# A change to a kernel

A Trainium2 kernel in raw Bass. Each change is traced through the code before it is run; then its result is given, and at the end why.

## The inputs

From the reference program:

~~~python
D_MODEL = 1024
BATCH = 1
SEQ = 1024
DEPTH = 1
HEAD_DIM_A = 128
KV_HEADS_A = 4
DILATED_GROUPS = ((128, 1), (512, 4), (2048, 16))
N_GROUPS_A = len(DILATED_GROUPS)
Q_HEADS_A = KV_HEADS_A * N_GROUPS_A
ROPE_THETA = 10000.0
GLA_HEADS = 4
GLA_DK = D_MODEL // 2 // GLA_HEADS
GLA_DV = D_MODEL // GLA_HEADS
GLA_LOWRANK = 16
GLA_GATE_TEMP = 16.0
GLA_CHUNK = 64
D_FF = -(-8 * D_MODEL // (3 * 256)) * 256
EPS = 1e-6
W_QA = Q_HEADS_A * HEAD_DIM_A
W_KA = KV_HEADS_A * HEAD_DIM_A
W_VA = KV_HEADS_A * HEAD_DIM_A
W_QB = GLA_HEADS * GLA_DK
W_KB = GLA_HEADS * GLA_DK
W_VB = GLA_HEADS * GLA_DV
W_RB = GLA_HEADS * GLA_DV
IN_SPLITS = (W_QA, W_KA, W_VA, W_QB, W_KB, W_VB, W_RB, GLA_LOWRANK, D_MODEL, D_MODEL)
D_IN = sum(IN_SPLITS)
D_OUT_A = W_VA
D_OUT_B = W_VB
kernel_name = "hybrid_dilated_attn_gla_swiglu"
_drawn_inputs = setup_inputs
def setup_inputs(seed: int = 0) -> dict:
    key = jax.random.key(seed)
    ks = jax.random.split(key, 20)
    f32 = jnp.float32
    def nrm(k, shape, scale):
        return jax.random.normal(k, shape, f32) * scale
    L = DEPTH
    return {
        "x": jax.random.normal(ks[0], (BATCH, SEQ, D_MODEL), f32),
        "positions": jax.random.randint(ks[1], (BATCH, 1), 0, 4096, dtype=jnp.int32)
                     + jnp.arange(SEQ, dtype=jnp.int32)[None, :],
        "norm1": 1.0 + nrm(ks[2], (L, D_MODEL), 0.05),
        "w_in": nrm(ks[3], (L, D_MODEL, D_IN), D_MODEL ** -0.5),
        "qn_a": 1.0 + nrm(ks[4], (L, HEAD_DIM_A), 0.05),
        "kn_a": 1.0 + nrm(ks[5], (L, HEAD_DIM_A), 0.05),
        "w_a_up": nrm(ks[6], (L, GLA_LOWRANK, W_KB), GLA_LOWRANK ** -0.5),
        "b_a": nrm(ks[7], (L, W_KB), 0.1),
        "gn_b": 1.0 + nrm(ks[8], (L, GLA_DV), 0.05),
        "w_proj_a": nrm(ks[9], (L, D_OUT_A, D_MODEL), D_OUT_A ** -0.5),
        "w_proj_b": nrm(ks[10], (L, D_OUT_B, D_MODEL), D_OUT_B ** -0.5),
        "w_out": nrm(ks[11], (L, D_MODEL, D_MODEL), 0.5 * D_MODEL ** -0.5),
        "norm2": 1.0 + nrm(ks[12], (L, D_MODEL), 0.05),
        "w_ffn_gate": nrm(ks[13], (L, D_MODEL, D_FF), D_MODEL ** -0.5),
        "w_ffn_up": nrm(ks[14], (L, D_MODEL, D_FF), D_MODEL ** -0.5),
        "w_ffn_down": nrm(ks[15], (L, D_FF, D_MODEL), 0.5 * D_FF ** -0.5),
    }
def setup_inputs(seed=0):
    import zlib
    import numpy as np
    out = dict(_drawn_inputs(seed))
    spreads = {}
    factors = {'norm1': 3.051,
     'qn_a': 8.0,
     'kn_a': 8.0,
     'w_a_up': 3.306,
     'b_a': 7.563,
     'gn_b': 7.083,
     'norm2': 2.828}
    for name, (base, spread) in spreads.items():
        noise = np.random.default_rng([zlib.crc32(name.encode()), seed]).standard_normal(out[name].shape)
        drawn = base * np.exp(spread * noise) if base else spread * noise
        out[name] = __import__('jax').numpy.asarray(drawn.astype(out[name].dtype))
    for name, factor in factors.items():
        out[name] = (out[name] * factor).astype(out[name].dtype)
    return out
~~~

## The kernel

This version passes the check below. Parts that the changes do not touch are left out, as marked.

~~~python
from contextlib import ExitStack
import concourse.bass as bass
from concourse import mybir
F32 = mybir.dt.float32
F32R = mybir.dt.float32r
I32 = mybir.dt.int32
ALU = mybir.AluOpType
ACT = mybir.ActivationFunctionType
AX = mybir.AxisListType
P = 128
HALF = 512
NEG = -1.0e30
# ... lines 13 to 18 left out
def decoder_layer(nc, x_d, pos_d, norm1_d, w_in_d, qn_d, kn_d, w_up_d, b_a_d, gn_d, w_pa_d, w_pb_d,
                  w_out_d, norm2_d, w_fg_d, w_fu_d, w_fd_d, inv_freq_d, out_d):
    S, D = x_d.shape[1], x_d.shape[2]
    NT = S // P
    NK = D // P
    FF = w_fg_d.shape[2]
    LR = w_up_d.shape[1]
    H = 4
    NG = 3
    DV = gn_d.shape[1]
    W_Q, W_KV, W_B = NG * H * P, H * P, H * P
    C_K = W_Q
    C_V = C_K + W_KV
    C_QB = C_V + W_KV
    C_KB = C_QB + W_B
    C_VB = C_KB + W_B
    C_RB = C_VB + H * DV
    C_AB = C_RB + H * DV
# ... lines 37 to 40 left out
    assert S == 1024 and D == 1024 and DV == 256 and C_G + 2 * D == w_in_d.shape[2]
    TA, TB, TC = 9, 6, 6
    A0, B0, C0 = 0, H * TA, H * (TA + TB)
# ... lines 44 to 59 left out
    gate_d = nc.dram_tensor("gate_scratch", (2 * NK, P, S), F32).ap()
# ... lines 61 to 68 left out
    def sem(name):
        return ctx.enter_context(nc.semaphore(name))
    def on(stack):
        def sb(name, shape, dt=F32):
            return stack.enter_context(nc.sbuf_tensor(name, shape, dt))
        return sb
    sb = on(ctx)
    ident = sb("ident", [P, P])
    small = sb("small", [P, 128])
    front = ExitStack()
    sb = on(front)
    act_hi = sb("act_hi", [P, NK, S], F32R)
    act_lo = sb("act_lo", [P, NK, S], F32R)
    w_raw = sb("w_raw", [P, 3, 1024])
    w_hi = sb("w_hi", [P, 3, 1024], F32R)
    w_lo = sb("w_lo", [P, 3, 1024], F32R)
# ... lines 85 to 95 left out
        sb = on(mem)
# ... lines 97 to 123 left out
    with ExitStack() as mem:
        sb = on(mem)
# ... lines 126 to 135 left out
        ab_raw = sb("ab_raw", [P, NK, LR])
        ab_w = sb("ab_w", [P, NK, 2 * LR], F32R)
# ... lines 138 to 140 left out
    with ExitStack() as mem:
        sb = on(mem)
# ... lines 143 to 147 left out
        state = sb("state", [P, 2, DV])
        obn = sb("obn", [P, 2, DV])
        osq = sb("osq", [P, DV])
        sb("rest_of_wb", [P, NG * S + NU * P - 4 * S - 5 * DV])
        vtok = sb("vtok", [P, NT, DV])
        att = sb("att", [P, NT, P])
        khat = sb("khat", [P, NT, P])
        qh = sb("qh", [P, S])
# ... lines 156 to 162 stand in the diff
        qf = sb("qf", [P, S])
        lvm = sb("lvm", [P, LV, P])
    with ExitStack() as mem:
        sb = on(mem)
        hold3 = sb("hold3", [P, to_tail])
        stage = sb("stage", [P, 4, S])
    with ExitStack() as mem:
        sb = on(mem)
# ... lines 171 to 183 left out
    wout = at(2 * NK * S + 9 * S + 2 * S // 4 + S + to_tail + 4 * S, "wout", [P, 4, 2, 1024], F32R)
# ... lines 185 to 193 left out
    with ExitStack() as mem:
        sb = on(mem)
        ca = sb("ca", [P, 6, 2, 4, HALF], F32R)
        p1b = sb("p1b", [P, 2, HALF])
        wr = sb("wr", [P, 2, NK, 2 * P])
# ... lines 199 to 202 left out
        ps = sb("ps", [P, 2, 2, HALF])
# ... lines 204 to 208 left out
        sb = on(mem)
# ... lines 210 to 218 left out
    bank = [ctx.enter_context(nc.psum_tensor(f"bank{i}", [P, HALF], F32)) for i in range(5)]
    lvl_ps = ctx.enter_context(nc.psum_tensor("lvl_ps", [P, 2, HALF], F32))
    bank7 = ctx.enter_context(nc.psum_tensor("bank7", [P, HALF], F32))
    banks = [*(b[:, :] for b in bank), lvl_ps[:, 0, :], lvl_ps[:, 1, :], bank7[:, :]]
    s_ps, pt_ps, o_ps = banks[2], banks[3], banks[4]
    score_ps = [banks[2], banks[7]]
    x_ps = [banks[5], banks[6]]
    ok_ps = banks[7]
    bank3 = banks[3]
    phase_end = sem("phase_end")
    raw_in = [sem(f"raw_in{i}") for i in range(3)]
    hi_done, lo_done = sem("hi_done"), sem("lo_done")
# ... lines 231 to 242 left out
    st_ready, st_evac = sem("st_ready"), sem("st_evac")
# ... lines 244 to 249 left out
    pt_ready, pt_evac, pv_ready, u_done = sem("pt_ready"), sem("pt_evac"), sem("pv_ready"), sem("u_done")
    stat_tr, stat_sbd, stat_out, stat_in = sem("stat_tr"), sem("stat_sbd"), sem("stat_out"), sem("stat_in")
    c_step, c_diff, c_exp, c_wgt = sem("c_step"), sem("c_diff"), sem("c_exp"), sem("c_wgt")
    wgt_out, wb_in, wb_mul, wb_sum, oa_out = (sem(n) for n in ("wgt_out", "wb_in", "wb_mul", "wb_sum", "oa_out"))
# ... lines 254 to 260 stand in the diff
    kv_ready, state_done = sem("kv_ready"), sem("state_done")
    o_sq, o_var, o_rstd, obn_done = sem("o_sq"), sem("o_var"), sem("o_rstd"), sem("obn_done")
    obt_ready, obt_evac, ob_gated, ob_out = sem("obt_ready"), sem("obt_evac"), sem("ob_gated"), sem("ob_out")
    stage_in = [sem(f"stage_in{i}") for i in range(4)]
    stage_hi, stage_lo = sem("stage_hi"), sem("stage_lo")
# ... lines 266 to 293 left out
    F0 = 2 * NK
# ... lines 295 to 304 left out
    def leave_phase(eng):
        eng.drain().then_inc(phase_end, 1)
    JOBS_A = {2: ["v0", "v1"], 3: ["v2", "a0"], 4: ["v3", "a1"], 5: ["v4", "a2", "b0"],
              6: ["v5", "a3", "b1"], 7: ["a4", "b2"], 8: ["a5", "b3", "s0"], 9: ["s1", "a6", "b4"],
# ... lines 309 to 316 stand in the diff
        old = [(j[0], int(j[1:]), h - 1) for j in TAIL_B.get(s, [])] if tail else []
        return old + own if s == 4 else own + old
    def rest_ps(c):
        return banks[4] if c % 2 else banks[7]
# ... lines 321 to 353 left out
    def ab(p_even, j):
        return banks[(0 if p_even else 3) + (0, 0, 2, 1, 2, 1, 1)[j]]
# ... lines 356 to 363 left out
    SETS = (XS, XS, YS, XS, YS, XS, XS)
# ... lines 365 to 367 left out
    def _(sp):
# ... lines 369 to 377 left out
        def free(n):
            sp.wait_ge(lo_done, n - 2)
# ... lines 380 to 387 left out
            free(k)
            load_a(0, k)
        with sp.Fori(1, H) as h:
            for k in range(TA):
# ... lines 392 to 398 stand in the diff
                load(B0 + TB * h + k, k, w_in[:, :, bass.ds(cols[k], P)])
        def load_m(n):
            free(C0 + n)
            if n >= N_MT:
# ... lines 403 to 406 left out
            cols = slice(2 * P * i + P * (k // 2), 2 * P * i + P * (k // 2) + P)
            if k in (0, 2):
                load(0, n, w_pa[:, :, cols], parts=H * P)
            elif k in (1, 3):
# ... lines 411 to 414 left out
            src = oa_d[i] if i < H else ob_d[i - H]
            alone(sp)
            sp.dma_start(stage[:, i % 4, :], src).then_inc(stage_in[i % 4], 16)
        load_m(0)
# ... lines 419 to 425 stand in the diff
        load_m(2)
        sp.wait_ge(ob_out, 16 * (H - 1))
        for i in range(4, N_ST):
            sp.wait_ge(stage_lo, i - 3)
# ... lines 430 to 453 left out
        def ffn_io(i, first=False, last=False):
# ... lines 455 to 457 left out
            elif not last:
# ... lines 459 to 466 left out
            elif not last:
# ... lines 468 to 525 left out
    def _(pool):
        pool.dma_start(gain1, norm1_d[0].rearrange("(kt p) -> p kt", p=P),
                       allow_slow_non_contiguous=True).then_inc(gain_in, 16)
        pool.memset(ident[:, :], 0.0).then_inc(pool_const, 1)
        pool.wait_ge(pool_const, 1)
        pool.affine_select(out=ident[:, :], in_=ident[:, :], compare_op=ALU.not_equal, fill=1.0, base=0,
# ... lines 532 to 536 left out
        def norm_rstd(j, size):
            for i in range(NT // size):
                cols = slice(size * i, size * i + size)
# ... lines 540 to 545 left out
        pool.iota(pari[:, :], pattern=[[1, P]], base=P, channel_multiplier=-1).then_inc(pool_const, 1)
        pool.wait_ge(pool_const, 4)
        pool.affine_select(out=near[:, :], in_=near[:, :], compare_op=ALU.is_ge, fill=NEG, base=0,
# ... lines 549 to 552 left out
        pool.affine_select(out=near[:, :], in_=near[:, :], compare_op=ALU.is_ge, fill=NEG, base=P,
# ... lines 554 to 595 left out
        def merge_weights(h):
# ... lines 597 to 599 left out
            pool.dma_start(wd.rearrange("g c t -> c g t"), e8[:, :, :]).then_inc(wgt_out, 16)
            pool.wait_ge(wgt_out, 16 * h + 16)
# ... lines 602 to 708 left out
        pool.wait_ge(kv_ready, 8 * H)
# ... lines 710 to 791 left out
    def _(act):
        def hi_tile(k, turn, width=1024):
            act.wait_ge(raw_in[slot_of(k)], 16 * turn)
            act.copy(w_hi[:, slot_of(k), 0:width], w_raw[:, slot_of(k), 0:width]).then_inc(hi_done, 1)
        def norm_hi(j, gain):
# ... lines 797 to 805 left out
            for g in range(2 * NK):
                xh, kt = g // NK, g % NK
                if j == 0 and g % 2 == 0 and g < NK:
                    square(4 + g // 2)
                if j == 0 and g == 4:
                    act.wait_ge(ab_in, 16)
                    act.copy(ab_w[:, :, 0:LR], ab_raw[:, :, :]).then_inc(ab_hi_done, 1)
# ... lines 813 to 815 left out
                act.activation(act_hi[:, kt, HALF * xh:HALF * xh + HALF], banks[g % 8], ACT.Copy,
# ... lines 817 to 819 left out
        hi_tile(0, 1)
        hi_tile(1, 1)
# ... lines 822 to 827 left out
        act.copy(ab_t[:, 0:HALF], banks[2][0:2 * LR, :]).then_inc(ab_done, 1)
        act.copy(ab_t[:, HALF:S], banks[3][0:2 * LR, :]).then_inc(ab_done, 1)
# ... lines 830 to 835 left out
        def act_head_a(h, behind):
            for s in range(2 * TA):
                k, xh = s // 2, s % 2
                if xh == 0:
                    act.wait_ge(st_ready, 2 * TA * h + 2 * k)
                    hi_tile(k + 2, 3 * h + (k + 2) // 3 + 1)
                act.wait_ge(st_ready, 2 * TA * h + s + 1)
# ... lines 843 to 845 left out
                elif k <= 4:
# ... lines 847 to 852 left out
                act.copy(dst, banks[xh]).then_inc(st_evac, 1)
                if k > 4:
                    act.wait_ge(st_evac, 2 * TA * h + s + 1)
                    act.dma_start(gate_d[bass.ds(4 * h + k - 5, 1)].rearrange("a p t -> (a p) t")
                                  [:, HALF * xh:HALF * xh + HALF], gbuf[:, xh, :]).then_inc(gate_out[xh], 16)
                for job in JOBS_A.get(s, []):
                    j = int(job[1:])
                    if job[0] == "v":
                        act.wait_ge(vtr_ready, 6 * h + j + 1)
                        act.wait_ge(pv_ready, NB * h)
                        act.copy(vt[:, 4 * j:4 * j + 4, :],
                                 x_ps[X_ORDER.index(job) % 2].rearrange("p (u d) -> p u d", d=P)
                                 ).then_inc(v_evac, 1)
                    elif job[0] == "a":
# ... lines 867 to 871 left out
                    elif job[0] == "b":
                        act.wait_ge(t2_ready, 8 * h + j + 1)
                        act.wait_ge(s_ready, NB * h)
                        act.copy(qk_t[:, j // 2, HALF * (j % 2):HALF * (j % 2) + HALF],
                                 x_ps[X_ORDER.index(job) % 2]).then_inc(t2_evac, 1)
                    else:
                        if 2 <= j < NB + 2:
# ... lines 879 to 888 left out
                            act.copy(o, i_).then_inc(pt_evac, 1)
# ... lines 890 to 902 left out
            act.copy(stat_sb[:, :], pt_ps[0:2 * NU, 0:P]).then_inc(stat_sbd, 1)
# ... lines 904 to 906 left out
        act.wait_ge(gate_out[0], 16 * 2 * NK)
        act.wait_ge(gate_out[1], 16 * 2 * NK)
        leave_phase(act)
        enter_phase(act, 2)
        def act_head(h, tail):
            base = 2 * B0 + 2 * TB * h
            act.wait_ge(z_ready, 2 * h)
            act.wait_ge(z_min, 2 * h)
            act.copy(w_up_h[:, :], w_up[:, bass.ds(P * h, P)]).then_inc(up_copied, 1)
            act.copy(b_a_h[:, :], b_a[:, bass.ds(h, 1)]).then_inc(up_copied, 1)
# ... lines 917 to 926 left out
            def act_e(p):
# ... lines 928 to 932 left out
                if tail:
                    act.wait_ge(kv_ready, 8 * (h - 1) + 2 * p + 2)
                act.activation(t, bcum[:, 2 * P * p:2 * P * p + 2 * P], ACT.Exp,
                               scale=1.0 / TEMP).then_inc(e_done, 1)
                if tail:
                    act.wait_ge(state_done, 8 * (h - 1) + 2 * p + 2)
                act.activation(elast[:, 2 * p:2 * p + 2], bcum[:, 2 * P * p + P - 1:2 * P * p + 2 * P:P],
                               ACT.Exp, scale=1.0 / TEMP).then_inc(el_done, 1)
            for s in range(2 * TB):
# ... lines 942 to 948 stand in the diff
                    act.copy(kf[:, HALF * xh:HALF * xh + HALF], banks[xh]).then_inc(st_evac, 1)
                elif k == 1:
                    act.mul(qf[:, HALF * xh:HALF * xh + HALF], banks[xh], SCALE).then_inc(st_evac, 1)
                else:
# ... lines 953 to 974 stand in the diff
                        act.copy(khat[:, j, :], s_ps[:, P * (j % 4):P * (j % 4) + P]).then_inc(kh_evac, 1)
                    else:
                        (act_m if kind == "m" else act_t)(jh, j)
                if s in E_AFTER:
                    act_e(E_AFTER[s])
                if tail and s == 2:
                    act_silu(h - 1)
                if not tail and s == 1:
                    act_weights(H - 1)
        E_AFTER = {2: 0, 3: 1, 5: 2, 6: 3}
        def act_silu(h):
            act.wait_ge(st_evac, 2 * B0 + 2 * TB * (h + 1))
            act.activation(g_t[:, :, :], g_t[:, :, :], ACT.Silu).then_inc(g_done, 1)
            act.preload_act_table_set("natural_log_exp_and_others")
        def act_square(h, j, ps):
            n = 8 * h + j
            act.wait_ge(kv_ready, n + 1)
            act.wait_ge(o_sq, n)
            act.activation(osq[:, :], ps[:, 0:DV], ACT.Square,
                           accum_out=ost[:, 0, j:j + 1]).then_inc(o_sq, 1)
        def act_normed(h, j, ps):
            act.wait_ge(o_rstd, 8 * h + j + 1)
            act.wait_ge(obt_ready, 8 * h + (j - 1 if j >= 2 else 0))
            act.activation(obn[:, j % 2, :], ps[:, 0:DV], ACT.Copy,
# ... lines 999 to 1002 left out
        def act_t(h, j):
            act.wait_ge(obt_ready, 8 * h + j + 1)
            act.wait_ge(ob_out, 16 * h)
            act.copy(ob_t[:, :, P * j:P * j + P],
                     bank3[:, 0:2 * P].rearrange("p (e t) -> p e t", e=2)).then_inc(obt_evac, 1)
# ... lines 1008 to 1010 left out
        def split_hi(i):
# ... lines 1012 to 1014 left out
            if i == H:
                act.wait_ge(st_ready, 2 * B0 + 2 * TB * H)
# ... lines 1017 to 1022 left out
            dst = oa_hi[:, i, :] if i < H else act_hi[:, i - H, :]
            act.copy(dst, src).then_inc(stage_hi, 1)
# ... lines 1025 to 1042 left out
        hi_tile(2, C0 // 3 + 1)
# ... lines 1044 to 1051 left out
        def hi_y(it, w):
# ... lines 1053 to 1056 left out
            act.copy(y_hi[xh][:, 2 * (it % 2) + f, :], gl[:, xh, 0, :]).then_inc(yhi_done, 1)
        for n, (it, k) in enumerate(MT):
            if n:
                used(n - 1)
                if n + 2 < N_MT:
                    hi_tile((n + 2) % 3, C0 // 3 + (n + 2) // 3 + 1)
            if n == N_MT - 1:
                for kt in range(4):
                    m = N_MT + kt
                    act.wait_ge(raw_in[m % 3], 16 * (C0 // 3 + m // 3 + 1))
                    act.copy(wout[:, kt, 0, :], w_raw[:, m % 3, :]).then_inc(hi_done, 1)
# ... lines 1068 to 1075 left out
        def turned(tt):
            cols = slice(P * (tt % 4), P * (tt % 4) + P)
            for kh, b in enumerate(turn_banks(tt)):
                f = ((f11, f12), (f21, f22))[tt // 4][kh]
                act.wait_ge(nt_ready, F0 + 2 * tt + kh + 1)
                act.copy(f[:, :, cols], banks[b].rearrange("p (kt n) -> p kt n", n=P)).then_inc(nt_hi, 1)
        def a_tile_hi(tt):
            cols = slice(P * tt, P * tt + P)
            act.wait_ge(nt_hi, F0 + 2 * tt + 2)
            act.copy(ca[:, 0, 0, :, cols], f11[:, :, cols]).then_inc(ah_done, 1)
            act.copy(ca[:, 1, 0, :, cols], f12[:, :, cols]).then_inc(ah_done, 1)
        def s1_hi(tt):
            cols = slice(P * (tt - 4), P * (tt - 4) + P)
            act.wait_ge(sum_dve, 2 * (tt - 4) + 1)
            act.copy(ca[:, 2, 0, :, cols], s1f[:, :, :]).then_inc(ah_done, 1)
        def s2_hi(tt):
            cols = slice(P * (tt - 4), P * (tt - 4) + P)
            act.wait_ge(sum_dve, 2 * (tt - 4) + 2)
            act.copy(ca[:, 3, 0, :, cols], s2f[:, :, cols]).then_inc(ah_done, 1)
        def a_hi(j, src):
            for h2 in range(2):
                part = slice(2 * h2, 2 * h2 + 2)
                act.copy(cav(j, 0, part), src[:, part, :]).then_inc(ah_done, 1)
        def w_hi_gu(p, e, j, i):
# ... lines 1100 to 1106 left out
            act.copy(wq_hi[:, w_slot(p, j), :].rearrange("p (kt n) -> p kt n", n=P), src).then_inc(whi_done, 1)
# ... lines 1108 to 1116 left out
        act.wait_ge(lo_done, C0 + N_MT + 4)
# ... lines 1118 to 1138 left out
        act.copy(p1b[:, 0, :], ab(True, 0)).then_inc(p1_done, 1)
# ... lines 1140 to 1143 left out
        act.copy(p1b[:, 1, :], ab(False, 0)).then_inc(p1_done, 1)
# ... lines 1145 to 1180 left out
        def pair_act(p, e, i, last=False):
# ... lines 1182 to 1187 left out
            act.copy(p1b[:, e, :], ab(e == 0, 0)).then_inc(p1_done, 1)
# ... lines 1189 to 1214 left out
        def d_hi(n):
# ... lines 1216 to 1219 left out
            act.copy(wq_hi[:, n % 4, :], rx[:, n % 8, :]).then_inc(whi_done, 1)
# ... lines 1221 to 1226 left out
            act.copy(wq_hi[:, t_slot(n), :], src).then_inc(whi_done, 1)
# ... lines 1228 to 1230 left out
        act.copy(p1b[:, 1, :], ab(False, 0)).then_inc(p1_done, 1)
# ... lines 1232 to 1241 left out
        for n in range(3, NSTEP):
            d_hi(n)
            if n == FK + 1:
                for m in range(4):
                    act.wait_ge(dprod, m + 1)
                    act.copy(pd[:, 0, m, :], banks[XS[m]]).then_inc(p1_done, 1)
    @block.vector
    def _(dve):
        def lo_tile(n, k, width=1024):
            dve.wait_ge(hi_done, n + 1)
            dve.tensor_tensor(w_lo[:, slot_of(k), 0:width], w_raw[:, slot_of(k), 0:width],
                              w_hi[:, slot_of(k), 0:width].bitcast(F32), ALU.subtract).then_inc(lo_done, 1)
# ... lines 1254 to 1322 left out
        def merge_diffs(h):
# ... lines 1324 to 1328 left out
            dve.wait_ge(wgt_out, 16 * h)
# ... lines 1330 to 1342 left out
        def merge_mul(h, g):
# ... lines 1344 to 1348 left out
            elif g == 1:
# ... lines 1350 to 1355 left out
        def dve_head_a(h, behind):
            for s in range(2 * TA):
                k, xh = s // 2, s % 2
                if xh == 0:
                    lo_tile(TA * h + k + 2, k + 2)
                for job in JOBS_A.get(s, []):
                    j = int(job[1:])
                    if job[0] == "a":
                        n = 8 * h + j
                        ps = x_ps[X_ORDER.index(job) % 2].rearrange("p (t d) -> p t d", d=P)
# ... lines 1366 to 1373 left out
                        for i in range(4):
                            dve.scalar_tensor_tensor(out=qg[:, i, :], in0=ps[:, i, :], scalar=qk_st[:, 2, j, i:i + 1],
# ... lines 1376 to 1391 left out
                    elif job[0] == "s":
# ... lines 1393 to 1426 left out
        def dve_head(h, tail):
            def dve_z(xh):
# ... lines 1429 to 1438 left out
                for c in range(4):
                    cols = slice(HALF * xh + P * c, HALF * xh + P * c + P)
                    dve.tensor_tensor_scan(bcum[:, cols], zm[:, P * c:P * c + P], za[:, P * c:P * c + P], 0.0,
                                           ALU.add, ALU.subtract).then_inc(b_done, 1)
            def dve_f(p):
                cols = slice(2 * P * p, 2 * P * p + 2 * P)
                if p == 0:
                    dve.wait_ge(st_evac, 2 * B0 + 2 * TB * h + 3)
                if p == 2:
                    dve.wait_ge(st_evac, 2 * B0 + 2 * TB * h + 4)
# ... lines 1449 to 1461 left out
            def dve_l(c):
# ... lines 1463 to 1470 left out
                if c == 0:
                    dve.wait_ge(kv_ready, 8 * h)
                dve.tensor_reduce(att[:, c, :], lvm[:, :, :].rearrange("p l t -> p t l"), AX.X,
                                  ALU.add).then_inc(att_done, 1)
# ... lines 1475 to 1481 stand in the diff
                    elif kind == "l":
                        if not tail and j == 0:
                            dve.wait_ge(pool_const, 8 + 24)
                        dve_l(j)
                    elif kind == "m":
# ... lines 1487 to 1489 left out
                if tail and s == 4:
                    dve_gate(h - 1)
                if not tail and s == 0:
                    merge_diffs(H - 1)
                if not tail and s == 1:
                    merge_norm(H - 1)
                if not tail and s == 3:
                    merge_mul(H - 1, 0)
                if not tail and s == 4:
# ... lines 1499 to 1501 left out
        def dve_m(h, c, ps):
            n = 8 * h + c
            dve.wait_ge(o_sq, n + 1)
            if c == 0:
                dve.tensor_copy(state[:, 1, :], ps[:, DV:2 * DV]).then_inc(state_done, 1)
            else:
                dve.wait_ge(state_done, n)
                dve.wait_ge(el_done, 4 * h + c // 2 + 1)
                dve.scalar_tensor_tensor(out=state[:, (c + 1) % 2, :], in0=state[:, c % 2, :],
                                         scalar=elast[:, c:c + 1], in1=ps[:, DV:2 * DV],
                                         op0=ALU.mult, op1=ALU.add).then_inc(state_done, 1)
            dve.tensor_scalar(ost[:, 1, c:c + 1], ost[:, 0, c:c + 1], 1.0 / DV, EPS,
                              ALU.mult, ALU.add).then_inc(o_var, 1)
        def dve_gate(h):
            dve.wait_ge(g_done, h + 1)
            for j in range(4):
                e, xh = j // 2, j % 2
                dve.wait_ge(obt_evac, 8 * h + 4 * xh + 4)
# ... lines 1520 to 1526 left out
        def split_lo(i):
            dve.wait_ge(stage_hi, i + 1)
            src = stage[:, i % 4, :] if i < N_ST else ob_t[:, i - N_ST, :]
            hi, lo = (oa_hi[:, i, :], oa_lo[:, i, :]) if i < H else (act_hi[:, i - H, :], act_lo[:, i - H, :])
# ... lines 1531 to 1541 left out
        lo_tile(C0 + 2, 2)
        leave_phase(dve)
        enter_phase(dve, 3)
        def merge(it, w):
# ... lines 1546 to 1550 left out
            dve.tensor_tensor(a, banks[b + xh], a, ALU.mult).then_inc(mix_step, 1)
            dve.tensor_tensor(g, banks[b + 2 + xh], g, ALU.mult).then_inc(mix_step, 1)
# ... lines 1553 to 1557 left out
        def down_add(base, d):
            tt, nh = d // 2, d % 2
            dve.wait_ge(down_ready, base + d + 1)
            t = xk[:, tt, HALF * nh:HALF * nh + HALF]
            if d == 0:
                dve.wait_ge(acc_done, base)
            if base == 0 and d % 8 == 0:
                dve.wait_ge(xk_in[d // 8], 16 * NT // 2)
            dve.tensor_tensor(t, banks[4 + d % 4], t, ALU.add).then_inc(acc_done, 1)
        for n, (it, k) in enumerate(MT):
            if n and k != 4 and n + 2 < N_MT:
                lo_tile(C0 + n + 2, (n + 2) % 3)
            if n == N_MT - 1:
                for kt in range(4):
                    m = N_MT + kt
                    dve.wait_ge(hi_done, C0 + m + 1)
                    dve.tensor_tensor(wout[:, kt, 1, :], w_raw[:, m % 3, :], wout[:, kt, 0, :].bitcast(F32),
                                      ALU.subtract).then_inc(lo_done, 1)
# ... lines 1576 to 1578 left out
            if k == 4:
                for d in range(16):
                    if d == 4:
                        lo_tile(C0 + n + 2, (n + 2) % 3)
# ... lines 1583 to 1591 left out
        def a_tile_lo(tt):
            cols = slice(P * tt, P * tt + P)
# ... lines 1594 to 1597 left out
        def s1_sum(tt):
            cols = slice(P * (tt - 4), P * (tt - 4) + P)
# ... lines 1600 to 1602 left out
        def s1_lo(tt, num):
            cols = slice(P * (tt - 4), P * (tt - 4) + P)
# ... lines 1605 to 1608 left out
        def s2_lo(tt, num):
            cols = slice(P * (tt - 4), P * (tt - 4) + P)
# ... lines 1611 to 1613 left out
        def a_lo(j, src, num):
            for h2 in range(2):
                part = slice(2 * h2, 2 * h2 + 2)
# ... lines 1617 to 1863 left out
    def _(pe):
        def three(ps, lhs_hi, lhs_lo, rhs_hi, rhs_lo, first, last, onto=False):
            pe.matmul(ps, lhs_hi, rhs_hi, start=first, stop=False, skip_group_check=onto)
            pe.matmul(ps, lhs_hi, rhs_lo, start=False, stop=False, skip_group_check=onto)
            return pe.matmul(ps, lhs_lo, rhs_hi, start=False, stop=last, skip_group_check=onto)
        def stream(ps, k, hi, lo, xh, kts=NK, staged=0):
            for kt in range(kts):
                if staged:
                    pe.wait_ge(stage_lo, staged + kt + 1)
                cols = slice(P * kt, P * kt + P)
                t = slice(HALF * xh, HALF * xh + HALF)
                mm = three(ps, w_hi[:, slot_of(k), cols], w_lo[:, slot_of(k), cols],
                           hi[:, kt, t], lo[:, kt, t], kt == 0, kt == kts - 1)
            return mm
        def norm_turn(j, xt):
            for g in range(2 * NK):
                xh, kt = g // NK, g % NK
# ... lines 1881 to 1883 left out
                for i in range(4):
                    tt = 4 * xh + i
                    mm = pe.transpose(banks[g % 8][:, P * i:P * i + P],
                                      xt[:, tt, P * kt:P * kt + P], ident[:, :])
                mm.then_inc(nt_ready, 1)
# ... lines 1889 to 1891 left out
        for xh in range(2):
            pe.wait_ge(nt_lo, 16 if xh else 11)
            t = slice(HALF * xh, HALF * xh + HALF)
            for kt in range(NK):
                pe.matmul(banks[2 + xh][0:2 * LR, :], ab_w[:, kt, :], act_hi[:, kt, t], start=(kt == 0), stop=False)
                mm = pe.matmul(banks[2 + xh][0:2 * LR, :], ab_w[:, kt, :], act_lo[:, kt, t], start=False,
                               stop=(kt == NK - 1))
            mm.then_inc(ab_ready, 1)
        leave_phase(pe)
        def pe_head_a(h, behind):
            def x_bank(job):
# ... lines 1903 to 1905 left out
                else:
                    kind, j = X_ORDER[at - 2][0], int(X_ORDER[at - 2][1:])
                    if kind == "v":
                        pe.wait_ge(v_evac, 6 * h + j + 1)
                    elif kind == "a":
# ... lines 1911 to 1914 left out
            def pe_s(b):
# ... lines 1916 to 1923 left out
                for i in range(2):
# ... lines 1925 to 1929 left out
                    elif g == 1:
# ... lines 1931 to 1934 left out
                    mm = pe.matmul(o if prev else o[:, P:], q, kk, start=True, stop=True)
                mm.then_inc(s_ready, 1)
            def pe_t(b):
# ... lines 1938 to 1941 left out
                for i in range(2):
                    _, _, prev = unit(b, i)
                    for kb in range(0 if prev else 1, 2):
                        at = P * (2 * i + kb)
                        mm = pe.transpose(pt_ps[:, at:at + P], sm[:, b % 3, i, P * kb:P * kb + P], ident[:, :])
                mm.then_inc(pt_ready, 1)
            def pe_pv(b):
# ... lines 1949 to 1952 left out
                for i in range(2):
# ... lines 1954 to 1958 left out
                    mm = pe.matmul(o, vt[:, u, :], pt[:, b % 2, i, 1, :], start=not prev, stop=True)
                mm.then_inc(pv_ready, 1)
            for s in range(2 * TA):
                k, xh = s // 2, s % 2
                if xh == 0:
                    pe.wait_ge(lo_done, TA * h + k + 1)
                if s or behind:
                    pe.wait_ge(st_evac, 2 * TA * h + s - 1)
                stream(banks[xh], k, act_hi, act_lo, xh).then_inc(st_ready, 1)
                for job in JOBS_A.get(s, []):
                    j = int(job[1:])
                    if job[0] == "v":
                        ps = x_bank(job)
                        pe.wait_ge(st_evac, 2 * TA * h + (1 if j == 0 else 2))
                        for i in range(4):
                            u = 4 * j + i
                            mm = pe.transpose(ps[:, P * i:P * i + P], tokens(v_raw[:, :], u // 8, u % 8), ident[:, :])
                        mm.then_inc(vtr_ready, 1)
                    elif job[0] == "a":
                        ps = x_bank(job)
                        pe.wait_ge(st_evac, 2 * TA * h + j + 3)
                        for i in range(4):
                            mm = pe.transpose(ps[:, P * i:P * i + P], qk_raw[:, j % 2, P * i:P * i + P], ident[:, :])
                        mm.then_inc(t1_ready, 1)
                    elif job[0] == "b":
                        ps = x_bank(job)
                        pe.wait_ge(rot_done, 16 * h + 2 * j + 2)
                        for i in range(4):
                            mm = pe.transpose(ps[:, P * i:P * i + P], rot[:, j % 2, i, :], ident[:, :])
                        mm.then_inc(t2_ready, 1)
# ... lines 1989 to 1996 left out
            pe.wait_ge(pt_evac, NB * h + NB)
            alone(pe)
            pe.transpose(pt_ps[0:2 * NU, 0:P], stats[:, :], ident[:, :]).then_inc(stat_tr, 1)
        pe_head_a(0, False)
# ... lines 2001 to 2006 stand in the diff
                after_a = {0: (u_done, NB * H), 4: (neg_max, NB * H), 5: (stat_sbd, H)}
            else:
                after_a = {}
            def pe_z(xh):
                n = 2 * h + xh
                if xh == 0:
                    pe.wait_ge(up_copied, 2 * h + 2)
                pe.wait_ge(z_abs, n)
# ... lines 2015 to 2029 stand in the diff
                pe.wait_ge(f_done, 36 * h + 9 * p + 9)
                if c % 4 == 0:
                    pe.wait_ge(st_evac, base + 3 + c // 4)
                pe.wait_ge(l_mask, 2 * n)
# ... lines 2034 to 2036 left out
                ct = slice(P * c, P * c + P)
                pe.matmul(lvl_ps[:, 1, 3 * P:4 * P], kf[:, ct], qf[:, ct], start=True, stop=True
                          ).then_inc(l_ready, 1)
                pe.wait_ge(kh_evac, 8 * h + c)
                pe.transpose(s_ps[:, P * (c % 4):P * (c % 4) + P], fbuf[:, p % 2, 7, cols], ident[:, :]
# ... lines 2042 to 2051 stand in the diff
                    pe.wait_ge(t2_evac, 8 * H)
# ... lines 2053 to 2060 stand in the diff
                        (pe_m if kind == "m" else pe_t)(jh, j)
        def pe_m(h, c, ps=ok_ps, other=0):
            n = 8 * h + c
# ... lines 2064 to 2070 stand in the diff
            if c:
                pe.matmul(ps[:, 0:DV], qh[:, P * c:P * c + P], state[:, c % 2, :], start=False, stop=True)
            pe.matmul(ps[:, DV:2 * DV], khat[:, c, :], vtok[:, c, :], start=True, stop=True
                      ).then_inc(kv_ready, 1)
# ... lines 2075 to 2081 stand in the diff
        pe_head(0, False)
        with pe.Fori(1, H) as h:
            pe_head(h, True)
        for c in range(4, 8):
            pe_m(H - 1, c, rest_ps(c), 1 if c > 4 else 0)
            if c == 7:
                pe.wait_ge(st_evac, 2 * B0 + 2 * TB * H)
                pe.wait_ge(stage_lo, H)
                pe.wait_ge(lo_done, C0 + 1)
                stream(banks[0], 0, oa_hi, oa_lo, 0, H).then_inc(mix_ready, 1)
# ... lines 2092 to 2094 left out
        def mix(it, f):
            b = mix_base(it, f)
            for k in (2 * f, 2 * f + 1):
                n = n_of[(it, k)]
                pe.wait_ge(lo_done, C0 + n + 1)
                for xh in range(2):
# ... lines 2101 to 2103 left out
                    if k % 2 == 0:
                        if b == 0 and 4 * it + w >= 2:
                            pe.wait_ge(y_done, 4 * it + w - 1)
                        stream(banks[b + xh], n, oa_hi, oa_lo, xh, H).then_inc(mix_ready, 1)
                    else:
                        stream(banks[b + 2 + xh], n, act_hi, act_lo, xh,
                               staged=H if it == 0 and k == 1 and xh == 0 else 0).then_inc(mix_ready, 1)
        def down(it):
            pe.wait_ge(lo_done, C0 + n_of[(it, 5)] + 1)
            for d in range(16):
# ... lines 2114 to 2117 left out
                cols = slice(P * (tt % 4), P * (tt % 4) + P)
                out = slice(HALF * nh, HALF * nh + HALF)
                for kt in range(2):
                    ky, sl = 2 * (it % 2) + kt, (n_of[(it, 4)] + kt) % 3
                    mm = three(banks[4 + d % 4], y_hi[tt // 4][:, ky, cols], y_lo[tt // 4][:, ky, cols],
                               w_hi[:, sl, out], w_lo[:, sl, out], kt == 0, kt == 1)
                mm.then_inc(down_ready, 1)
        def turn(tt):
            pe.wait_ge(xn_done, NT + tt + 1)
            for kh, b in enumerate(turn_banks(tt)):
                for i in range(4):
                    mm = pe.transpose(banks[b][:, P * i:P * i + P],
                                      xn[:, HALF * kh + P * i:HALF * kh + P * i + P], ident[:, :])
                mm.then_inc(nt_ready, 1)
# ... lines 2132 to 2137 left out
        for d in range(16):
# ... lines 2139 to 2142 left out
            cols = slice(P * (tt % 4), P * (tt % 4) + P)
            out = slice(HALF * nh, HALF * nh + HALF)
            for kt in range(4):
                if d == 0:
                    pe.wait_ge(lo_done, C0 + N_MT + kt + 1)
                mm = three(banks[4 + d % 4], y_hi[tt // 4][:, kt, cols], y_lo[tt // 4][:, kt, cols],
                           wout[:, kt, 0, out], wout[:, kt, 1, out], kt == 0, kt == 3)
            mm.then_inc(down_ready, 1)
# ... lines 2151 to 2156 left out
        def product(p, e, j, start=False):
# ... lines 2158 to 2161 left out
            for kt in range(4):
                w, sl = slice(P * kt, P * kt + P), w_slot(p, j)
                mm = three(ps_, wq_hi[:, sl, w], wq_lo[:, sl, w], cav(j, 0, kt), cav(j, 1, kt),
                           j in (0, 2, 3) and kt == 0, kt == 3, onto=j not in (0, 2, 3))
            return mm
# ... lines 2167 to 2206 left out
        for n in range(NSTEP):
            q, kt = n // FK, n % FK
            pe.wait_ge(wlo_done, W0 + 2 * n + 2)
            for m in range(4):
# ... lines 2211 to 2229 left out
                toks = slice(P * m, P * m + P)
                mm = three(banks[SETS[q][m]], wq_hi[:, n % 4, toks], wq_lo[:, n % 4, toks],
                           wq_hi[:, t_slot(n), :], wq_lo[:, t_slot(n), :],
                           q in (0, 2, 3) and kt == 0, kt == FK - 1, onto=q not in (0, 2, 3))
                if kt == FK - 1:
                    mm.then_inc(dprod, 1)
            if kt < FK - 1:
                mm.then_inc(prod, 1)
# ... lines 2238 to 2256 left out
~~~

## The check

Each version is built for the chip and then run in the instruction-level simulator with its race detector on. The run must end, and the outputs must be finite and agree with the reference within bounds. A version can fail by a data race, a semaphore race, a deadlock, NaN or inf, wrong values, a read of memory that it has not written, or a refusal by the build. The simulator fills memory that was never written with NaN and refuses most reads of bytes that still belong to an earlier tile.

## Change 1, to the kernel above

~~~diff
--- before.py
+++ after.py
@@ -156,7 +156,6 @@
         to_tail = LV * P + P + HALF + NG * S + NU * P + NT * DV + 3 * S
         bcum = sb("bcum", [P, S])
         za = sb("za", [P, HALF])
-        raw2 = sb("raw2", [P, 2, HALF])
         dbuf = sb("dbuf", [P, 8, 2 * P])
         fbuf = sb("fbuf", [P, 2, 8, 2 * P])
         kf = sb("kf", [P, S])
@@ -254,7 +253,6 @@
     up_copied, z_ready, z_abs, z_min, z_ln, b_done = (sem(n) for n in
                                                       ("up_copied", "z_ready", "z_abs", "z_min", "z_ln", "b_done"))
     d_done, e_done, f_done, el_done = sem("d_done"), sem("e_done"), sem("f_done"), sem("el_done")
-    vb_ready, vb_evac = sem("vb_ready"), sem("vb_evac")
     g_done = sem("g_done")
     l_ready, l_mask, att_done = sem("l_ready"), sem("l_mask"), sem("att_done")
     kh_ready, kh_evac = sem("kh_ready"), sem("kh_evac")
@@ -309,8 +307,9 @@
               10: ["s2", "a7", "b5"], 11: ["s3", "b6"], 12: ["s4", "s5", "b7"], 13: ["s6", "s7"],
               14: ["s8", "s9"], 15: ["s10", "s11"], 16: ["s12", "s13"], 17: ["s14"]}
     X_ORDER = [j for s in sorted(JOBS_A) for j in JOBS_A[s] if j[0] in "vab"]
-    JOBS_B = {0: ["z0"], 1: ["z1"], 4: ["l0"], 5: ["v0", "l1"], 6: ["v1", "l2"], 7: ["v2", "l3"],
-              8: ["v3", "m0", "l4"], 9: ["t0", "m1", "l5"], 10: ["t1", "m2", "l6"], 11: ["t2", "m3", "l7"]}
+    JOBS_B = {0: ["z0"], 1: ["z1"], 4: ["l0"], 5: ["l1"], 6: ["l2"], 7: ["l3"],
+              8: ["m0", "l4"], 9: ["t0", "m1", "l5"], 10: ["t1", "m2", "l6"], 11: ["t2", "m3", "l7"]}
+    HI_B = {0: [2], 1: [3], 2: [4], 4: [5, 6], 5: [7]}
     TAIL_B = {0: ["t3", "m4"], 1: ["t4", "m5"], 2: ["t5", "m6"], 3: ["t6", "m7"], 4: ["t7"]}
     def jobs_b(s, h, tail):
         own = [(j[0], int(j[1:]), h) for j in JOBS_B.get(s, [])]
@@ -392,7 +391,7 @@
                 free(A0 + TA * h + k)
                 load_a(h, k)
         with sp.Fori(0, H) as h:
-            cols = [C_KB + P * h, C_QB + P * h, C_VB + DV * h, C_VB + DV * h + P,
+            cols = [C_KB + P * h, C_QB + P * h, C_VB + DV * h + P, C_VB + DV * h,
                     C_RB + DV * h, C_RB + DV * h + P]
             for k in range(TB):
                 free(B0 + TB * h + k)
@@ -419,7 +418,6 @@
         load_m(1)
         sp.wait_ge(f_done, 36 * H)
         sp.wait_ge(el_done, 4 * H)
-        sp.wait_ge(vb_ready, 4 * H)
         sp.wait_ge(oa_out, 16 * H)
         for i in range(4):
             load_output(i)
@@ -942,7 +940,8 @@
                 k, xh = s // 2, s % 2
                 if xh == 0:
                     act.wait_ge(st_ready, base + 2 * k)
-                    hi_tile(k + 2, B0 // 3 + 2 * h + (k + 2) // 3 + 1)
+                    for n in HI_B.get(k, []):
+                        hi_tile(n, B0 // 3 + 2 * h + n // 3 + 1)
                 act.wait_ge(st_ready, base + s + 1)
                 if k == 0:
                     act.wait_ge(l_ready, 8 * h)
@@ -953,22 +952,18 @@
                     if not tail and s == 8:
                         act.wait_ge(oa_out, 16 * H)
                     if s < 8:
-                        act.wait_ge(vb_ready, 4 * h + (s - 5 if s >= 6 else 0))
-                        act.copy(raw2[:, xh, :], banks[xh]).then_inc(st_evac, 1)
+                        if s == 4:
+                            act.wait_ge(kv_ready, 8 * h)
+                            if not tail:
+                                act.wait_ge(wgt_out, 16 * H)
+                        act.copy(vtok[:, 2 * (s - 4):2 * (s - 4) + 2, :],
+                                 banks[xh].rearrange("p (c d) -> p c d", d=DV)).then_inc(st_evac, 1)
                     else:
                         act.wait_ge(ob_gated, 4 * h)
                         act.copy(g_t[:, (s - 8) // 2, HALF * xh:HALF * xh + HALF], banks[xh]).then_inc(st_evac, 1)
                 for kind, j, jh in jobs_b(s, h, tail):
                     if kind == "z":
                         act_z(j)
-                    elif kind == "v":
-                        e, vh = j // 2, j % 2
-                        act.wait_ge(vb_ready, 4 * h + j + 1)
-                        act.wait_ge(kv_ready, 8 * h)
-                        if not tail and j == 0:
-                            act.wait_ge(wgt_out, 16 * H)
-                        act.copy(vtok[:, 4 * vh:4 * vh + 4, P * e:P * e + P],
-                                 bank3.rearrange("p (c d) -> p c d", d=P)).then_inc(vb_evac, 1)
                     elif kind == "l":
                         act.wait_ge(kh_ready, 8 * h + j + 1)
                         act.wait_ge(kv_ready, 8 * h)
@@ -1475,7 +1470,8 @@
             for s in range(2 * TB):
                 k, xh = s // 2, s % 2
                 if xh == 0:
-                    lo_tile(B0 + TB * h + k + 2, k + 2)
+                    for n in HI_B.get(k, []):
+                        lo_tile(B0 + TB * h + n, n)
                 for kind, j, jh in jobs_b(s, h, tail):
                     if kind == "z":
                         dve_z(j)
@@ -2001,6 +1997,15 @@
         with pe.Fori(1, H) as h:
             pe_head_a(h, True)
         leave_phase(pe)
+        def v_stream(ps, j):
+            for i in range(2):
+                toks = slice(P * (2 * j + i), P * (2 * j + i) + P)
+                o = ps[:, DV * i:DV * i + DV].rearrange("p (e d) -> p e d", d=P)
+                for kt in range(NK):
+                    cols = slice(P * kt, P * kt + P)
+                    mm = three(o, act_hi[:, kt, toks], act_lo[:, kt, toks],
+                               w_hi[:, 0:3:2, cols], w_lo[:, 0:3:2, cols], kt == 0, kt == NK - 1)
+            return mm
         def pe_head(h, tail):
             base = 2 * B0 + 2 * TB * h
             if not tail:
@@ -2015,15 +2020,6 @@
                 pe.wait_ge(z_min, n)
                 pe.matmul(o_ps, w_up_h[:, :], ab_t[:, HALF * xh:HALF * xh + HALF], start=True,
                           stop=True).then_inc(z_ready, 1)
-            def pe_v(j):
-                pe.wait_ge(st_evac, base + 4 + j + 1)
-                if j == 0:
-                    pe.wait_ge(obt_evac, 8 * h)
-                else:
-                    pe.wait_ge(vb_evac, 4 * h + j)
-                for i in range(4):
-                    mm = pe.transpose(bank3[:, P * i:P * i + P], raw2[:, j % 2, P * i:P * i + P], ident[:, :])
-                mm.then_inc(vb_ready, 1)
             def pe_l(c):
                 p, cols = c // 2, slice(P * (c % 2), P * (c % 2) + P)
                 n = 8 * h + c
@@ -2042,10 +2038,13 @@
                              ).then_inc(kh_ready, 1)
             for s in range(2 * TB):
                 k, xh = s // 2, s % 2
-                if xh == 0:
-                    pe.wait_ge(lo_done, B0 + TB * h + k + 1)
+                if xh == 0 and k != 3:
+                    pe.wait_ge(lo_done, B0 + TB * h + (4 if k == 2 else k + 1))
                 pe.wait_ge(st_evac, base + s - 1)
-                stream(banks[xh], k, act_hi, act_lo, xh).then_inc(st_ready, 1)
+                if 4 <= s < 8:
+                    v_stream(banks[xh], s - 4).then_inc(st_ready, 1)
+                else:
+                    stream(banks[xh], k, act_hi, act_lo, xh).then_inc(st_ready, 1)
                 if s in after_a:
                     pe.wait_ge(*after_a[s])
                 if not tail and s == 4:
@@ -2053,8 +2052,6 @@
                 for kind, j, jh in jobs_b(s, h, tail):
                     if kind == "z":
                         pe_z(j)
-                    elif kind == "v":
-                        pe_v(j)
                     elif kind == "l":
                         pe_l(j)
                     else:
@@ -2064,7 +2061,7 @@
             p, cols = c // 2, slice(P * (c % 2), P * (c % 2) + P)
             pe.wait_ge(att_done, n + 1)
             pe.wait_ge(kh_evac, n + 1)
-            pe.wait_ge(vb_evac, 4 * h + 3 + c // 4)
+            pe.wait_ge(st_evac, 2 * B0 + 2 * TB * h + 5 + c // 2)
             pe.wait_ge(obn_done, n - other)
             pe.wait_ge(state_done, n)
             pe.matmul(ps[:, 0:DV], att[:, c, :], vtok[:, c, :], start=True, stop=(c == 0))
@@ -2075,7 +2072,6 @@
         def pe_t(h, c):
             pe.wait_ge(obn_done, 8 * h + c + 1)
             pe.wait_ge(obt_evac, 8 * h + c)
-            pe.wait_ge(vb_evac, 4 * h + 4)
             for e in range(2):
                 mm = pe.transpose(bank3[:, P * e:P * e + P], obn[:, c % 2, P * e:P * e + P], ident[:, :])
             mm.then_inc(obt_ready, 1)
~~~

### Trace

1. Hunks in order.
- Layout: `raw2` ([P,2,HALF], 1024 floats per partition) goes; `dbuf`, `fbuf`, `kf`, `qf`, `lvm` slide down 4 KiB.
- Semaphores `vb_ready`, `vb_evac` go.
- `JOBS_B` loses v0..v3; `HI_B` is new.
- SP: V tile 2 becomes the second half of the head, tile 3 the first half.
- SP: the `vb_ready` wait before `load_output` goes.
- ACT: hi tiles follow `HI_B`; s 4..7 evacuate banks 0/1 straight to `vtok`; job v goes.
- DVE: lo tiles follow `HI_B`.
- PE: `v_stream` is new, `pe_v` goes, `lo_done` waits move, `pe_m` waits on `st_evac`, `pe_t` loses one wait.

2. Is the new product right? `three(o, act_hi[:, kt, toks], ..., w_hi[:, 0:3:2, cols], ...)` has 128 tokens stationary and slots 0 and 2 moving, N=256. Tile 3 lies in slot 0 and holds `C_VB + DV*h`, so e=0; tile 2 lies in slot 2 and holds the second half, e=1. The output half i of the bank is [tokens, 256 features], within 512 columns. The evacuation writes `vtok[:, 2*(s-4):2*(s-4)+2, :]`: s=4 gives chunks 0,1 and s=7 gives 6,7. This matches `toks = P*(2j+i)`. Values agree.

3. Can the second `start` in one bank spoil the first half? i=0 has completed all its matmuls when i=1 clears the bits. The Trainium skill's PSUM page says that `first_mm` clears bits, not data, so half 0 stays. Operands keep F32R in SBUF, output fp32 in PSUM.

4. Weight slots. h=0: `HI_B` k=0 makes tile 2, k=1 tile 3 in slot 0 after `st_ready` base+2 (tile 0 read), k=2 tile 4 in slot 1 after base+4, k=4 tiles 5 and 6 in slots 2 and 0 after base+8 (all v streams read), k=5 tile 7 in slot 1 after base+10. PE at s=4 waits lo_done B0+4, so tiles 0..3; s=8 waits +5, s=10 waits +6. Every count has its producer. Raw turn n//3 is unchanged, and n=6,7 are the next head's 0,1. `free(n)` on SP asks for lo of tile n-3: tile 5 needs lo 2, tile 6 needs lo 3. No cycle.

5. `vtok` overwrite. At s=4 ACT waits `kv_ready` 8h; the tail's m7 is issued at s=3 and increments on the last of its matmuls, so old readers are over. For h=0 it waits `wgt_out` 16*H, as job v0 did. Could this earlier wait deadlock? Its feeders printed here, `act_weights`, `merge_diffs`, `merge_norm`, sit at s=0 and s=1 on ACT and DVE, before s=4. Pool's order there is left out.

6. Readers of the new `vtok`: `pe_m` waits 2*B0+2*TB*h+5+c//2. c=0 needs 5 (s=4 done), c=3 needs 6, c=7 needs 8. Correct for tail jobs too, since h there is the job's head.

7. Bank 3: the removed `vb_evac` waits guarded the v transposes, which no longer exist. `pe_t` keeps `obt_evac` 8h+c. The phase A use as `pt_ps` ends under `after_a[5]`, at s=5, before t0 at s=9.

8. Now the layout. `to_tail` is computed just before `bcum`, and `stage` sits after `hold3` of that size, so stage [0,4096) floats begins where `bcum` begins. `to_tail` ends with `NT*DV + 3*S`, which are vtok, att, khat and qh, in agreement with this. Before: bcum 0..1024, za ..1536, raw2 ..2560, dbuf 2560..4608, so stage ended within dbuf. After: dbuf 1536..3584, fbuf 3584..7680. `stage[:, 3, :]` is 3072..4096 and now covers floats 0..511 of fbuf, which is `fbuf[:, 0, 0:2, :]`.

9. Is the load of `stage[:, 3, :]` ordered after the last reads of those bytes? `load_output(3)` runs after `load_m(0)`, `load_m(1)`, and waits `f_done` 36*H, `el_done` 4*H, `oa_out` 16*H. Those suited bcum and dbuf; the vb_ready wait suited raw2. fbuf's half 0 is last filled for p=2 of head H-1 and is read by PE in `pe_l(4)` at s=8 and `pe_l(5)` at s=9 (`fbuf[:, p % 2, ...]`; the level matmuls are in left-out lines, slot 7 is printed).

10. Does any wait imply these reads? `free(C0+1)` asks lo_done C0-1, that is tile 4 of the last head, converted at k=2. `el_done` 4*H comes from `act_e(3)` at s=6. `oa_out` is phase A's output. `f_done` 36*H says that p=3 has been written: half 1 of fbuf, whose previous readers are l2 and l3 at s=7. A double buffer gives no ordering against the p=2 readers of half 0. SP can thus overwrite half 0 while l4 or l5 has yet to read.

11. What could close it? DVE's `dve_f(3)` might be placed after `dve_l(5)`, which follows PE's `l_ready`; its placement is in left-out lines. PE needs p=3 at l6, s=10, so a placement after s=7 or s=8 is just as open, and the E activations at s=5 and s=6 favour an early one. `alone(sp)` is not printed. No printed line orders it.

12. The shifted dbuf, fbuf, kf, qf, lvm against the late phase A buffers: that layout is left out, so nothing is claimed.

13. Weighing: arithmetic, slots, turns, banks and counts of the new V path hold, and no deadlock shows. The fault met first would be the DMA into `stage[:, 3, :]` against PE's reads of `fbuf[:, 0, 0:2, :]` in the last head, since the slide took fbuf into stage's range and the waits name only the writers of fbuf. A data race is forecast, with doubt left by the unseen place of `dve_f(3)`.

Verdict before the run: it fails with a data race (chance of passing: 36 in 100).

### Result

The version failed with a data race.

~~~text
RaceCondition: Single-core race (core 0)
WRITE(stage) without proper synchronization with prior op READ(fbuf) which is PE instruction #4400, but this WRITE is only synchronized with PE instructions through #4373. The current op is SDMA packets on HWDGE queue of SP (qSPDynamicHW) engines 0,1,2,3,4,5,6,7,8,9,10,11,12,13,14,15 (#74 on engine 0).
Prior Instruction I-9884 :  PE Matmult wait:S[l_mask]>=R[PE_tmp_9881] out=[dt.float32@lvl_ps_set:[[1024, 128], [1, 128]]] in=[dt.float32@fbuf_set:[[4096, 128], [1, 128]], dt.float32@fbuf_set:[[4096, 128], [1, 128]]] start_tensor_calc=True stop_tensor_calc=True tile_size=(128, 128) tile_position=(0, 0) 
Current Instruction I-255 :  SP DMACopy out=[dt.float32@stage_set+3072:[[4096, 128], [1, 1024]]] in=[dt.float32@oa_scratch_set+393216:[[1024, 128], [1, 1024]]] queue=qSPDynamicHW mode=Copy oob_is_err=True cce_op=AluOpType.bypass single_packet=False ant_dge_precooked=True  update:S[stage_in3]+=16
~~~

## Trying a fix

Steps 8 to 10 found it: `stage_set+3072` is `stage[:, 3, :]`, reaching `fbuf[:, 0, 0:2, :]`. The DMA is synchronized with PE only through #4373, while PE #4400 reads `fbuf`. A repair can make SP wait for `pe_l(5)`; its closing transpose raises `kh_ready` to `8 * H - 2`.

~~~diff
--- before.py
+++ after.py
@@ -419,4 +419,5 @@
         sp.wait_ge(f_done, 36 * H)
         sp.wait_ge(el_done, 4 * H)
+        sp.wait_ge(kh_ready, 8 * H - 2)
         sp.wait_ge(oa_out, 16 * H)
         for i in range(4):
~~~

PE raises `kh_ready` eight times per head, and the count `8 * H - 2` comes from `pe_l(5)`, after both blocks that read half 0 of `fbuf`; `pe_l(6)` and `pe_l(7)` read half 1, beyond `stage`. PE needs no staged output before that point, and both next weight tiles are already requested, so no cycle shows. The remaining risk is a later overlap in the left-out phase 3 layout, which the first race may have hidden. Chance of passing: 86 in 100.

The patched version passed the check.

The pass confirms in the simulator that waiting for `kh_ready` at `8 * H - 2` closes the race and brings no deadlock; the patched version was not run on a chip. It cures the fault and keeps the whole change. It orders more than the race asks for: the wait also holds back `load_output(0)` to `load_output(2)`, whose 3072 floats end before `fbuf`. Placed inside the loop, just before `load_output(3)`, it would spare them.

## Why change 1 failed

A DMA into reused bytes has to wait for their last reader when that reader is a compute instruction, as PE's matmuls are here. The Trainium skill's DMA and architecture pages supply the rule: a DMA that one engine issues is ordered after another engine's compute only through semaphores. Before the change no such wait was needed, since the 1024 floats of `raw2` kept `fbuf` at 4608, beyond the end of `stage`. A chip could overwrite the factors before PE reads them (not run).

The trace in hindsight. Steps 8 to 11 decided it: the overlap of 512 floats, then the missing wait for PE's reads. One slip, in step 10: "whose previous readers are l2 and l3 at s=7"; `JOBS_B` puts l2 at s=6 and l3 at s=7, which does not alter the finding.

Step 11 rested on the left-out placement of `dve_f(3)`. The message settles that doubt: no wait covers the read. Step 12 left the shifted layout against the phase A buffers open. The patched version keeps the shifted offsets, and its pass shows no further fault from them. The pass also supports steps 2 to 7 on the new V path, both in the simulator only.

To carry over. When a change deletes or resizes a buffer in a hand-stacked layout, recompute which later buffers slide under memory reused by another phase. Check that the reuse waits for their last readers, not only for their writers.
